# A change to a kernel

A Trainium2 kernel in raw Bass. Each change is traced through the code before it is run; then its result is given, and at the end why.

## The inputs

From the reference program:

~~~python
D_MODEL = 2048
BATCH = 1
SEQ = 256
DEPTH = 2
CHUNK = 64
N_MIXERS = 2
N_A = (DEPTH + N_MIXERS - 1) // N_MIXERS
N_B = DEPTH // N_MIXERS
A_HEADS = 16
A_HEAD_DIM = D_MODEL // A_HEADS
A_LEFT_CHUNKS = 8
A_PAD = A_LEFT_CHUNKS * CHUNK
A_BAND = (A_LEFT_CHUNKS + 1) * CHUNK
A_REL_CLIP = 128
B_HEADS = 8
B_QK_DIM = D_MODEL // (2 * B_HEADS)
B_V_DIM = 2 * B_QK_DIM
Q_BLOCK = 128
T5_BUCKETS = 32
T5_MAX_DIST = 128
D_FF = 4 * D_MODEL
EPS = 1e-6
NEG_INF = -1e30
kernel_name = "hybrid_chunkband_diffattn_sqrelu_trunk"
_drawn_inputs = setup_inputs
def setup_inputs(seed: int = 0) -> dict:
    key = jax.random.key(seed)
    ks = jax.random.split(key, 12)
    f32 = jnp.float32
    x = jax.random.normal(ks[0], (BATCH, SEQ, D_MODEL), f32)
    norm_g = 1.0 + 0.05 * jax.random.normal(ks[1], (DEPTH, 4, D_MODEL), f32)
    a_w_qkv = jax.random.normal(ks[2], (N_A, D_MODEL, 3 * D_MODEL), f32) * D_MODEL ** -0.5
    a_w_o = jax.random.normal(ks[3], (N_A, D_MODEL, D_MODEL), f32) * D_MODEL ** -0.5
    a_rel_bias = 0.5 * jax.random.normal(ks[4], (N_A, 2 * A_REL_CLIP + 1, A_HEADS), f32)
    b_w_qkv = jax.random.normal(ks[5], (N_B, D_MODEL, 3 * D_MODEL), f32) * D_MODEL ** -0.5
    b_w_o = jax.random.normal(ks[6], (N_B, D_MODEL, D_MODEL), f32) * D_MODEL ** -0.5
    b_lambda = 0.1 * jax.random.normal(ks[7], (N_B, 4, B_QK_DIM), f32)
    b_subln_g = 1.0 + 0.05 * jax.random.normal(ks[8], (N_B, B_V_DIM), f32)
    t5_bias = 0.5 * jax.random.normal(ks[9], (T5_BUCKETS, B_HEADS), f32)
    w_up = jax.random.normal(ks[10], (DEPTH, D_MODEL, D_FF), f32) * D_MODEL ** -0.5
    w_down = jax.random.normal(ks[11], (DEPTH, D_FF, D_MODEL), f32) * D_FF ** -0.5
    return {"x": x, "norm_g": norm_g, "a_w_qkv": a_w_qkv, "a_w_o": a_w_o,
            "a_rel_bias": a_rel_bias, "b_w_qkv": b_w_qkv, "b_w_o": b_w_o,
            "b_lambda": b_lambda, "b_subln_g": b_subln_g, "t5_bias": t5_bias,
            "w_up": w_up, "w_down": w_down}
def setup_inputs(seed=0):
    import zlib
    import numpy as np
    out = dict(_drawn_inputs(seed))
    spreads = {}
    factors = {}
    for name, (base, spread) in spreads.items():
        noise = np.random.default_rng([zlib.crc32(name.encode()), seed]).standard_normal(out[name].shape)
        drawn = base * np.exp(spread * noise) if base else spread * noise
        out[name] = jnp.asarray(drawn.astype(out[name].dtype))
    for name, factor in factors.items():
        out[name] = (out[name] * factor).astype(out[name].dtype)
    return out
~~~

## The kernel

This version passes the check below. Parts that the changes do not touch are left out, as marked.

~~~python
from contextlib import ExitStack
import math
import numpy as np
import concourse.bass as bass
from concourse import mybir
F32 = mybir.dt.float32
F32R = mybir.dt.float32r
ALU = mybir.AluOpType
ACT = mybir.ActivationFunctionType
AX_X = mybir.AxisListType.X
MULT, ADD, SUB, MAX = ALU.mult, ALU.add, ALU.subtract, ALU.max
P = 128
# ... lines 13 to 16 left out
NB = 512
SUBS = 8
SLOTS = 4
def t5_runs(buckets, lo, hi):
    half = buckets // 2
# ... lines 22 to 36 left out
def trunk_kernel(nc, x, norm_g, a_w_qkv, a_w_o, a_rel_bias, b_w_qkv, b_w_o, b_lambda,
                 b_subln_g, t5_bias, w_up, w_down, out):
    _, SEQ, D = x.shape
    DEPTH = norm_g.shape[0]
    F = w_up.shape[2]
    C = D // P
    T = SEQ // P
# ... lines 44 to 47 left out
    VB = b_subln_g.shape[1]
    GROUPS = F // D
    SCALE = float(P) ** -0.5
    LAMBDA_INIT = 0.8 - 0.6 * math.exp(-0.3 * 1)
    REL = SEQ + P - 1
    assert (D, SEQ, T, C, DEPTH) == (2048, 256, 2, 16, 2) and A_HEADS == 16 and B_HEADS == 8 and VB == 256
    LOGW = SEQ + P
    QH = NB // P
    QUADS = D // NB
    BQ = QH // 2
    O = 3 * QUADS
    MLP = O + 4
    PER_LAYER = MLP + 8 * GROUPS
# ... lines 61 to 73 stand in the diff
            return ctx.enter_context(nc.sbuf_tensor(name, shape, dt))
        def sem(name):
            return ctx.enter_context(nc.semaphore(name))
        raw = sb("raw", [P, SLOTS, 4, NB])
        w_hi = sb("w_hi", [P, SLOTS, 2, NB], F32R)
        w_lo = sb("w_lo", [P, SLOTS, 2, NB], F32R)
        h = sb("h", [P, T, D])
        xT = sb("xT", [P, C, 2, SEQ], F32R)
        xT_hi, xT_lo = xT[:, :, 0, :], xT[:, :, 1, :]
        oh_hi = sb("oh_hi", [P, C, SEQ], F32R)
        oh_lo = sb("oh_lo", [P, C, SEQ], F32R)
        with (nc.sbuf_tensor("qT", [P, QH, SEQ], F32) as qT,
              nc.sbuf_tensor("kT", [P, QH, SEQ], F32) as kT,
              nc.sbuf_tensor("v", [P, T, NB], F32) as v,
              nc.sbuf_tensor("s_sb", [P, 2, LOGW], F32) as s_sb,
              nc.sbuf_tensor("p_sb", [P, QH, LOGW], F32) as p_sb,
              nc.sbuf_tensor("ojunk", [P, T, VB], F32) as ojunk,
              nc.sbuf_tensor("on_sb", [P, T, VB], F32) as on_sb):
            pass
        y = sb("y", [P, T, D])
# ... lines 94 to 96 left out
        ybank = [rl[:, 2 * t:2 * t + 2, :].rearrange("p a b -> p (a b)") for t in range(T)]
# ... lines 98 to 100 left out
        gain = sb("gain", [P, D])
        gcol = sb("gcol", [P, 2 * DEPTH, C])
# ... lines 103 to 115 left out
        ssy = sb("ssy", [P, T, 4])
        ssh = sb("ssh", [P, T, BLOCKS])
        ss = sb("ss", [P, T])
        var = sb("var", [P, T])
        rstd = sb("rstd", [P, T])
        rpre = sb("rpre", [P, T])
        rq = sb("rq", [P, T])
# ... lines 123 to 127 left out
        banks = ctx.enter_context(nc.psum_tensor("banks", [P, 8, NB], F32))
        PS = [banks[:, n, :] for n in range(8)]
        TURN = PS[4:8]
        e_dram = [nc.dram_tensor(f"e{n}_dram", [A_HEADS, P, REL + 1], F32, kind="Internal").ap() for n in range(2)]
        landed = [sem(f"raw_landed{n}") for n in range(SLOTS)]
        hi_done = sem("hi_done")
# ... lines 134 to 139 stand in the diff
        gcol_done = sem("gcol_done")
# ... lines 141 to 146 stand in the diff
        e_made = sem("e_made")
        e_stored = sem("e_stored")
        bias_landed = sem("bias_landed")
        bias_used = sem("bias_used")
        ident_done = sem("ident_done")
# ... lines 152 to 155 left out
        h_done = sem("h_done")
# ... lines 157 to 166 left out
        hid_done = sem("hid_done")
# ... lines 168 to 183 left out
        o_split = sem("o_split")
# ... lines 185 to 187 left out
        out_done = sem("out_done")
# ... lines 189 to 192 left out
        up_w = [rows(w_up[n]) for n in range(DEPTH)]
        down_w = [rows(w_down[n]) for n in range(DEPTH)]
        def half_cols(t):
            return slice(0, SEQ) if t else slice(SEQ, LOGW)
        def at(plan, what, p):
            return [hd for hd, pos in enumerate(plan.get(what, [])) if pos == p]
        def plans(l):
            loop = dict(LOOP[l], L_BANK=(PS[6], PS[6] if l == 0 else PS[7]), T_BANK=PS[7] if l == 0 else PS[6],
                        O=PS[7], X_BANK=PS[6])
            end = dict(TAIL[l], L_BANK=(PS[6], PS[7]), T_BANK=PS[4], O=PS[5], X_BANK=PS[4])
# ... lines 203 to 209 left out
        def _(sp):
            def load(w, u, chunk, col, skip=0):
                for n in range(skip, SLOTS):
                    sp.wait_ge(lo_done, 8 * u + 2 * n + 2)
                    sp.dma_start(raw[:, n, :, :], w[:, bass.ds(chunk + 4 * n, 4), bass.ds(col, NB)]
                                 ).then_inc(landed[n], 16)
            for l in range(DEPTH):
# ... lines 217 to 222 stand in the diff
                    load(qkv_w[l], u0 + n, 0, n * D, skip=1 if l == n == 0 else 0)
                with sp.Fori(1, QUADS) as a:
                    for n in range(3):
                        load(qkv_w[l], u0 + 3 * a + n, 0, a * NB + n * D)
                for k in range(0, len(O_ORDER), 2):
                    n, s = O_ORDER[k]
                    slot = k // 2 % SLOTS
                    sp.wait_ge(lo_done, 8 * (u0 + O) + k + 2)
                    sp.dma_start(raw[:, slot, :, :], o_w[l][:, 2 * s:2 * s + 4, n * NB:(n + 1) * NB]
                                 ).then_inc(landed[slot], 16)
                with sp.Fori(0, GROUPS) as g:
                    with sp.Fori(0, 4) as i:
                        load(up_w[l], u0 + MLP + 8 * g + i, 0, g * D + i * NB)
# ... lines 236 to 244 stand in the diff
            def load_gain(n):
                if n:
                    pool.wait_ge(gain_used, 8 * n)
                pool.dma_start(gain[:, :], norm_g[n // 2, 1 + 2 * (n % 2), :].unsqueeze(0).to_broadcast([P, D])
                               ).then_inc(gain_landed, 16)
            def spread_bias(n, heads):
# ... lines 251 to 255 left out
                for hd in range(heads):
                    src = bass.AP(e_dram[n].tensor, hd * P * (REL + 1) + P - 1, [[REL, P], [1, SEQ]])
                    pool.dma_start(bias[:, hd, :], src).then_inc(bias_landed, 16)
# ... lines 259 to 299 left out
            power(7 + B_HEADS, rstd)
        @block.scalar
        def _(act):
            def split_hi(u, s, at_start=False):
                if at_start and s < 2:
                    act.wait_ge(landed[0] if s else w0_landed, 16)
                elif s % 2 == 0:
                    act.wait_ge(landed[s // 2], 16 * u + 16)
                act.wait_ge(sub_used, 8 * u + s + 1)
                act.activation(w_hi[:, s % SLOTS, :, :], raw[:, s // 2, 2 * (s % 2):2 * (s % 2) + 2, :],
                               ACT.Copy).then_inc(hi_done, 1)
            def split_ahead(u, p):
                split_hi(u + (p + AHEAD) // SUBS, (p + AHEAD) % SUBS)
            def unit_done(u):
                act.wait_ge(sub_used, 8 * u + 8 + SLOTS)
            def xT_split(n, q):
                if q == 0 and n == 0:
                    act.wait_ge(gcol_done, 1)
                act.wait_ge(tp_done, 8 * n + q + 1)
                for c in (2 * q, 2 * q + 1):
                    ins = act.activation(xT_hi[:, c, :], TURN[q % 4][:, (c % 2) * SEQ:(c % 2 + 1) * SEQ],
                                         ACT.Copy, scale=gcol[:, n, c:c + 1])
                ins.then_inc(xT_hi_done, 1)
# ... lines 323 to 329 stand in the diff
                for q in range(3):
                    xT_split(n, q)
            def entering(n, p):
                if 1 <= p <= 5:
                    xT_split(n, p + 2)
                if 1 <= p <= 4:
                    h_squares(n, p - 1)
            act.sem_inc(sub_used, SLOTS)
# ... lines 338 to 344 stand in the diff
                split_hi(0, q, at_start=True)
                xT_split(0, q)
            for l in range(DEPTH):
                u0 = l * PER_LAYER
                def attend_maps(plan, p, j0):
                    maps = 1 if l == 0 else 2
                    for hd in at(plan, "L", p):
                        for m in range(maps):
                            slot = maps * hd + m
                            act.wait_ge(max_done, j0 + slot + 1)
                            for t in range(T):
                                ins = act.activation(p_sb[:, slot, half_cols(t)], s_sb[:, slot % 2, half_cols(t)],
                                                     ACT.Exp, bias=nm[:, slot % 2, t:t + 1],
                                                     accum_out=rs[:, slot, t:t + 1])
                            ins.then_inc(probs_done, 1)
                def attend_heads(plan, p, n0, c0):
                    for hd in at(plan, "V", p):
                        n = n0 + hd
                        act.wait_ge(o_done, n + 1)
                        if l == 0:
                            act.activation(oh_hi[:, one(c0 + hd), :], plan["O"][:, 0:SEQ].unsqueeze(1), ACT.Copy
                                           ).then_inc(o_hi_done, 1)
                        else:
                            for t in range(T):
                                ins = act.activation(ojunk[:, t, :], plan["O"][:, t * VB:(t + 1) * VB], ACT.Square,
                                                     accum_out=ss[:, t:t + 1])
                            ins.then_inc(oss_done, 1)
                    for hd in at(plan, "X", p):
                        act.wait_ge(oT_done, n0 + hd + 1 - A_HEADS)
                        for e in range(VB // P):
                            ins = act.activation(oh_hi[:, one(c0 + 2 * hd + e), :],
                                                 plan["X_BANK"][:, e * SEQ:(e + 1) * SEQ].unsqueeze(1), ACT.Copy,
                                                 scale=gsubs[:, e:e + 1])
                        ins.then_inc(o_hi_done, 1)
# ... lines 379 to 382 left out
                def quad(a, attending):
                    u = u0 + 3 * a
                    for p in range(3 * SUBS):
# ... lines 386 to 391 left out
                        if p == Q_OUT:
                            unit_done(u)
                            if attending:
                                act.wait_ge(logits_done, A_HEADS * l + QH * a)
                            act.activation(qT[:, 0:2, :], PS[0][:, :].rearrange("p (a b) -> p a b", a=2), ACT.Copy
                                           ).then_inc(bank_free[0], 1)
                    unit_done(u + 2)
                    if not attending:
                        act.wait_ge(rstd_done, 1 + norms0)
                    act.activation(v[:, 0, :], PS[4][:, :], ACT.Copy, scale=rpre[:, 0:1]).then_inc(bank_free[0], 1)
# ... lines 402 to 405 left out
                    act.activation(lame[:, :], lamd[:, :], ACT.Exp).then_inc(lame_done, 1)
                quad(0, False)
                with act.Fori(1, QUADS) as a:
                    quad(a, True)
# ... lines 410 to 420 stand in the diff
                    if p < len(O_ORDER):
                        split_ahead(u0 + O, p)
                        attend_heads(end, p, heads0(l, QUADS - 1), QH * (QUADS - 1))
                        attend_maps(end, p, A_HEADS * l + QH * (QUADS - 1))
                enter(2 * l + 1)
                def up_out(g, n, p):
                    if p == 0:
                        unit_done(u0 + MLP + 8 * g + n)
                        b = 4 * (n % 2)
                        act.activation(cross[:, :, :], banks[:, b:b + 4, SEQ:NB], ACT.Copy).then_inc(cross_done, 1)
                    if p == 2:
                        act.wait_ge(relu_done, 4 * GROUPS * l + 4 * g + n + 1)
                        act.activation(oh_hi[:, 4 * n:4 * n + 4, :], rl[:, :, :], ACT.Square)
                        act.activation(sq[:, :, :], rl[:, :, :], ACT.Square).then_inc(sq_done, 1)
                def y_squares(n):
                    for t in range(T):
                        act.wait_ge(bank_free[t], u0 + PER_LAYER - 4 + n + 1 + 3)
                        if n:
                            act.wait_ge(y_squared, 16 * l + 8 + 2 * (n - 1) + t + 1)
                        act.activation(ybank[t], y[:, t, n * NB:(n + 1) * NB], ACT.Square,
                                       accum_out=ssy[:, t, n:n + 1]).then_inc(y_squared, 1)
                def group(g, first=False, last=False):
                    for n in range(8):
                        u = u0 + MLP + 8 * g + n
                        for p in range(SUBS):
                            if not last or l < DEPTH - 1 or n < 7 or p + AHEAD < SUBS:
                                split_ahead(u, p)
                            if first and n == 0:
                                entering(2 * l + 1, p)
                            if 1 <= n <= 4:
                                up_out(g, n - 1, p)
                            if last and n > 4 and p == 1:
                                y_squares(n - 5)
# ... lines 454 to 458 left out
                if l < DEPTH - 1:
                    enter(2 * l + 2)
        @block.vector
        def _(dve):
            steps = [0]
            def step(ins):
                ins.then_inc(order, 1)
# ... lines 466 to 469 left out
            def split_lo(u, s):
                dve.wait_ge(hi_done, 8 * u + s + 1)
                dve.tensor_tensor(w_lo[:, s % SLOTS, :, :], raw[:, s // 2, 2 * (s % 2):2 * (s % 2) + 2, :],
                                  w_hi[:, s % SLOTS, :, :].bitcast(F32), SUB).then_inc(lo_done, 1)
            def split_ahead(u, p):
                split_lo(u + (p + AHEAD) // SUBS, (p + AHEAD) % SUBS)
            def unit_done(u):
                dve.wait_ge(sub_used, 8 * u + 8 + SLOTS)
            def power(width, n):
                dve.tensor_scalar(var[:, :], ss[:, :], 1.0 / width, EPS, MULT, ADD).then_inc(var_done, 1)
                dve.wait_ge(rstd_done, n + 1)
# ... lines 481 to 491 stand in the diff
                        xT_lo[:, c, :], TURN[q % 4][:, (c % 2) * SEQ:(c % 2 + 1) * SEQ], gcol[:, n, c:c + 1],
                        xT_hi[:, c, :].bitcast(F32), MULT, SUB)
                ins.then_inc(xT_done, 1)
            def entering(n, p, last_block):
                if p == 0 and n:
                    update(n - 1, 3, last_block)
                if 1 <= p <= 5:
                    xT_split(n, p + 2)
                if p == 5:
                    dve.wait_ge(h_squared, 2 * BLOCKS * (n + 1))
                    after(step(dve.reduce_sum(ss[:, :], ssh[:, :, :], AX_X)))
                    power(D, norm_index(2 * n))
                    dve.tensor_scalar(rq[:, :], rpre[:, :], SCALE, None, MULT).then_inc(rq_done, 1)
            def spread_rstd(n):
                dve.wait_ge(rB_done, n + 1)
# ... lines 507 to 525 stand in the diff
                    update(n, k, last_block)
                if final:
                    update(n, 2, last_block)
                    update(n, 3, last_block)
                else:
                    xT_split(n + 1, 0)
                    update(n, 2, last_block)
                    xT_split(n + 1, 1)
                    xT_split(n + 1, 2)
            def y_end(t):
                return y[:, t, (BLOCKS - 1) * NB:D]
            def sq_end(t):
                return sbank[t]
# ... lines 539 to 544 stand in the diff
            for l in range(DEPTH):
                u0 = l * PER_LAYER
                maps = 1 if l == 0 else 2
                heads = A_HEADS if l == 0 else B_HEADS
                loop, end = plans(l)
                if l:
                    dve.wait_ge(misc_landed, 32)
                    for n in range(2):
                        ins = dve.tensor_tensor_reduce(out=lamj[:, n, :], in0=lam[:, 2 * n, :], in1=lam[:, 2 * n + 1, :],
                                                       scale=1.0, scalar=0.0, op0=MULT, op1=ADD,
                                                       accum_out=lamd[:, n:n + 1])
                    ins.then_inc(lam_done, 1)
                    step(dve.tensor_scalar(gsubs[:, :], gsub[:, :], 1.0 - LAMBDA_INIT, None, MULT))
                def soft_max(j, hd, slot, logits):
                    dve.wait_ge(logits_done, j + 1)
                    for t in (1, 0):
                        dve.scalar_tensor_tensor(s_sb[:, slot % 2, half_cols(t)], logits[:, half_cols(t)], rq[:, t:t + 1],
                                                 bias[:, one(hd), (1 - t) * P:SEQ], MULT, ADD
                                                 ).then_inc(biased, 1)
                    for n, t in enumerate((1, 0)):
                        dve.wait_ge(biased, 2 * j + n + 1)
                        ins = dve.reduce_max(mx[:, slot % 2, t:t + 1], s_sb[:, slot % 2, half_cols(t)], AX_X)
                    ins.then_inc(maxed, 1)
                    dve.wait_ge(maxed, j + 1)
                    dve.tensor_scalar(nm[:, slot % 2, :], mx[:, slot % 2, :], -1.0, None, MULT).then_inc(max_done, 1)
                def invert(j, slot):
                    dve.wait_ge(probs_done, j + 1)
                    dve.reciprocal(ri[:, slot, :], rs[:, slot, :]).then_inc(inverted, 1)
                    dve.wait_ge(inverted, j + 1)
                def normalise(j, slot, done):
                    invert(j, slot)
                    for t in range(T):
                        p = p_sb[:, slot, half_cols(t)]
                        ins = dve.tensor_scalar(p, p, ri[:, slot, t:t + 1], None, MULT)
                    ins.then_inc(done, 1)
                def attend(plan, p, j0, n0, b0, c0):
                    for hd in at(plan, "W", p):
                        n = n0 + hd - A_HEADS
                        dve.wait_ge(oss_done, n + 1)
                        dve.tensor_scalar(var[:, :], ss[:, :], 1.0 / VB, EPS, MULT, ADD).then_inc(var_done, 1)
                        dve.wait_ge(rstd_done, n + 6)
                        for t in range(T):
                            ins = dve.tensor_scalar(on_sb[:, t, :], plan["O"][:, t * VB:(t + 1) * VB],
                                                    rstd[:, t:t + 1], None, MULT)
                        ins.then_inc(on_done, 1)
                    for hd in at(plan, "V" if l == 0 else "X", p):
                        dve.wait_ge(o_hi_done, n0 + hd + 1)
                        if l == 0:
                            dve.tensor_tensor(oh_lo[:, one(c0 + hd), :], plan["O"][:, 0:SEQ].unsqueeze(1),
                                              oh_hi[:, one(c0 + hd), :].bitcast(F32), SUB).then_inc(o_split, 1)
                        else:
                            for e in range(VB // P):
                                c = one(c0 + 2 * hd + e)
                                dve.scalar_tensor_tensor(
                                    oh_lo[:, c, :], plan["X_BANK"][:, e * SEQ:(e + 1) * SEQ].unsqueeze(1),
                                    gsubs[:, e:e + 1], oh_hi[:, c, :].bitcast(F32), MULT, SUB).then_inc(o_split, 1)
                    for hd in at(plan, "N", p):
                        if l == 0:
                            normalise(j0 + hd, hd, attn_done)
                        else:
# ... lines 605 to 611 left out
                            for t in range(T):
                                p0, p1 = (p_sb[:, m, half_cols(t)] for m in (m0, m0 + 1))
                                ins = dve.scalar_tensor_tensor(p0, p1, ri[:, m0 + 1, t:t + 1], p0, MULT, ADD)
                            ins.then_inc(attn_done, 1)
                    for hd in at(plan, "L", p):
                        for m in range(maps):
                            slot = maps * hd + m
                            if plan is end and hd and l:
                                dve.wait_ge(probs_done, j0 + slot - 1)
                            soft_max(j0 + slot, b0 + hd, slot, plan["L_BANK"][slot % 2])
                def quad(a, attending):
                    u = u0 + 3 * a
                    for p in range(3 * SUBS):
# ... lines 625 to 632 left out
                        if p == Q_OUT:
                            unit_done(u)
                            if attending:
                                dve.wait_ge(logits_done, A_HEADS * l + QH * a)
                            dve.tensor_copy(qT[:, 2:4, :], PS[1][:, :].rearrange("p (a b) -> p a b", a=2)
                                            ).then_inc(bank_free[1], 1)
                        if p == K_OUT:
                            unit_done(u + 1)
                            dve.wait_ge(bank_free[0], u + 1 + 3)
                            for b in range(2):
                                dve.tensor_tensor(kT[:, 2 * b:2 * b + 2, :],
                                                  PS[2 + b][:, :].rearrange("p (a b) -> p a b", a=2),
                                                  rB[:, :].unsqueeze(1).to_broadcast([P, 2, SEQ]), MULT
                                                  ).then_inc(bank_free[b], 1)
                    unit_done(u + 2)
                    dve.tensor_scalar(v[:, 1, :], PS[5][:, :], rpre[:, 1:2], None, MULT).then_inc(bank_free[1], 1)
# ... lines 649 to 651 left out
                mask = step(dve.memset(bias[0:CHUNK, 0:heads, SEQ - CHUNK:SEQ], NEG_INF))
                after(mask)
                if l:
                    dve.wait_ge(lame_done, 1)
                    after(step(dve.tensor_tensor(neglam[:, :], lame[:, 1:2], lame[:, 0:1], SUB)))
# ... lines 657 to 676 stand in the diff
                                dve.sem_inc(bank_free[t], 1)
                    if p < len(O_ORDER):
# ... lines 679 to 685 stand in the diff
                        unit_done(u0 + MLP + 8 * g + n)
                        dve.wait_ge(cross_done, m + 1)
                        b = 4 * (n % 2)
                        dve.tensor_tensor(cross[:, :, :], banks[:, b:b + 4, 0:SEQ], cross[:, :, :], ADD
                                          ).then_inc(summed, 1)
                        dve.wait_ge(summed, m + 1)
                        for b in range(2):
                            dve.sem_inc(bank_free[b], 1)
                        dve.scalar_tensor_tensor(rl[:, :, :], cross[:, :, :], 0.0,
                                                 rB[:, :].unsqueeze(1).to_broadcast([P, 4, SEQ]), MAX, MULT
                                                 ).then_inc(relu_done, 1)
                    if p == 3:
                        dve.wait_ge(sq_done, m + 1)
# ... lines 699 to 707 stand in the diff
                        else:
                            dve.tensor_tensor(part, part, PS[2 * n + t], ADD).then_inc(bank_free[t], 1)
                def gained(n, dest, halves=range(T)):
                    for t in halves:
                        dve.tensor_tensor(dest(t), y[:, t, n * NB:(n + 1) * NB], gain[:, n * NB:(n + 1) * NB], MULT
                                          ).then_inc(gain_used, 1)
                def group(g, first=False, last=False):
                    for n in range(8):
                        u = u0 + MLP + 8 * g + n
                        for p in range(SUBS):
                            if not last or l < DEPTH - 1 or n < 7 or p + AHEAD < SUBS:
                                split_ahead(u, p)
                            if first and n == 0:
                                entering(2 * l + 1, p, y_end)
                            if 1 <= n <= 4:
                                up_out(g, n - 1, p)
                            if n > 4 and p == 0:
                                down_out(g, n - 5, first)
                            if last and n > 4 and p == 3:
                                if n == 5:
                                    dve.wait_ge(gain_landed, 16 * (2 * l + 2))
                                dve.wait_ge(y_squared, 16 * l + 8 + 2 * (n - 4))
# ... lines 730 to 736 stand in the diff
                group(GROUPS - 1, last=True)
                for t in range(T):
                    dve.wait_ge(bank_free[t], u0 + PER_LAYER + 3)
                post_norm(2 * l + 1, sq_end, l == DEPTH - 1, lambda t: gained(3, sq_end, (t,)))
        @block.tensor
        def _(pe):
            def take(u, s):
                pe.wait_ge(lo_done, 8 * u + s + 1 + SUBS)
            def turned(u, s, pair, ready, need):
                take(u, s)
                pe.wait_ge(ready, need)
                for c in (2 * s, 2 * s + 1):
                    for m in range(4):
                        acc = PS[2 * pair + m // 2][:, (m % 2) * SEQ:(m % 2 + 1) * SEQ]
                        hi = w_hi[:, s % SLOTS, c % 2, m * P:(m + 1) * P]
                        lo = w_lo[:, s % SLOTS, c % 2, m * P:(m + 1) * P]
                        pe.matmul(acc, hi, xT_hi[:, c, :], start=(c == 0 and m % 2 == 0), stop=False,
                                  skip_group_check=True)
                        pe.matmul(acc, hi, xT_lo[:, c, :], start=False, stop=False, skip_group_check=True)
                        ins = pe.matmul(acc, lo, xT_hi[:, c, :], start=False, stop=(c == C - 1),
                                        skip_group_check=True)
                ins.then_inc(sub_used, 1)
            def turned_wide(u, s, k, ready, need):
                take(u, s)
                pe.wait_ge(ready, need)
                for c in (2 * s, 2 * s + 1):
                    for m in range(4):
                        hi = w_hi[:, s % SLOTS, c % 2, m * P:(m + 1) * P]
                        lo = w_lo[:, s % SLOTS, c % 2, m * P:(m + 1) * P]
                        pe.matmul(PS[4 * k + m], hi, xT[:, c, :, :].rearrange("p a b -> p (a b)"), start=(c == 0),
                                  stop=False, skip_group_check=True)
# ... lines 768 to 792 stand in the diff
                    pe.wait_ge(xT_done, 8 * n + q - 3)
                for c in (2 * q, 2 * q + 1):
                    for t in range(T):
                        at_col = (c % 2) * SEQ + t * P
                        ins = pe.transpose(TURN[q % 4][:, at_col:at_col + P], h[:, t, c * P:(c + 1) * P], ident[:, :])
                ins.then_inc(tp_done, 1)
            def entering(n, p):
                for q in range(3) if p == 0 else [p + 2] if p <= 5 else []:
                    turn_h(n, q)
                if p == 7:
                    pe.wait_ge(rstd_done, norms[n] + 1)
                    pe.wait_ge(xT_done, 8 * (n + 1))
                    for t in range(T):
                        ins = pe.matmul(TURN[3][:, t * P:(t + 1) * P], rpre[:, t:t + 1].to_broadcast([P, P]),
                                        ident[:, :], start=True, stop=True)
                    ins.then_inc(rB_done, 1)
# ... lines 809 to 811 left out
            for n in range(2 * DEPTH):
                ins = pe.transpose(PS[3][:, n * C:(n + 1) * C], g_rows[:, n, :], ident[0:C, 0:C])
            ins.then_inc(g_turned, 1)
            for l in range(DEPTH):
                u0 = l * PER_LAYER
                maps = 1 if l == 0 else 2
                loop, end = plans(l)
                def attend(plan, p, j0, n0, u_free):
                    drain = plan is end
                    for hd in at(plan, "X", p):
                        pe.wait_ge(on_done, n0 + hd + 1 - A_HEADS)
                        if drain:
                            pe.wait_ge(pT_copied, n0 + 2)
                            if hd:
                                pe.wait_ge(o_split, A_HEADS + 2 * (n0 + hd - A_HEADS) + 1)
                        for e in range(VB // P):
                            for t in range(T):
                                ins = pe.transpose(plan["X_BANK"][:, e * SEQ + t * P:e * SEQ + (t + 1) * P],
                                                   on_sb[:, t, e * P:(e + 1) * P], ident[:, :])
                        ins.then_inc(oT_done, 1)
                    for hd in at(plan, "V", p):
# ... lines 833 to 835 left out
                        pT, acc = pT_sb[:, hd % 2, :], plan["O"]
                        if l == 0:
                            if drain and hd:
                                pe.wait_ge(o_split, n0 + hd + 1)
                            cols = slice(hd * P, (hd + 1) * P)
# ... lines 841 to 843 left out
                        else:
                            if drain and hd:
                                pe.wait_ge(on_done, n0 + hd - A_HEADS)
                            cols = slice(hd * VB, (hd + 1) * VB)
# ... lines 848 to 851 left out
                    for hd in at(plan, "T", p):
# ... lines 853 to 857 left out
                        elif l == 0:
                            pe.wait_ge(o_split, n0 + hd + 1)
                        for to, src in ((0, SEQ), (P, 0), (2 * P, P)):
                            ins = pe.transpose(plan["T_BANK"][:, to:to + P], p_sb[:, maps * hd, src:src + P],
                                               ident[:, :])
                        ins.then_inc(pT_done, 1)
                    for hd in at(plan, "L", p):
                        if hd == 0:
                            banks_read(u_free - 1)
                        if hd == 0 if l == 0 else not drain or hd == 0:
                            pe.wait_ge(o_split, 1 + (n0 + hd if l == 0 else A_HEADS + 2 * (n0 + hd - A_HEADS)))
                        for m in range(maps):
                            slot = maps * hd + m
                            acc = plan["L_BANK"][slot % 2]
                            if drain and slot >= 2:
                                pe.wait_ge(max_done, j0 + slot - 1)
                            pe.matmul(acc[:, 0:SEQ], qT[:, slot, P:SEQ], kT[:, slot, :], start=True, stop=True)
                            pe.matmul(acc[:, SEQ:LOGW], qT[:, slot, 0:P], kT[:, slot, 0:P], start=True, stop=True
                                      ).then_inc(logits_done, 1)
                def quad(a, attending):
                    u = u0 + 3 * a
                    for p in range(3 * SUBS):
                        n, s = p // SUBS, p % SUBS
# ... lines 881 to 888 left out
                        else:
                            straight(u + n, s, n, xT_done, 16 * l + s + 1, xT_hi, xT_lo)
                quad(0, False)
                with pe.Fori(1, QUADS) as a:
                    quad(a, True)
                for p, (n, s) in enumerate(O_ORDER):
                    a = QUADS - 1
# ... lines 896 to 902 stand in the diff
                            entering(2 * l + 1, SUBS * enter + s)
                        if s == 0:
                            banks_read(u - 1)
# ... lines 906 to 926 stand in the diff
    import numpy as _np
    import concourse.bacc as _bacc
    from concourse import mybir as _mybir
    from concourse.bass_utils import run_bass_kernel_spmd as _run
# ... lines 931 to 941 left out
~~~

## The check

Each version is built for the chip and then run in the instruction-level simulator with its race detector on. The run must end, and the outputs must be finite and agree with the reference within bounds. A version can fail by a data race, a semaphore race, a deadlock, NaN or inf, wrong values, a read of memory that it has not written, or a refusal by the build. The simulator fills memory that was never written with NaN and refuses most reads of bytes that still belong to an earlier tile.

## Change 1, to the kernel above

~~~diff
--- before.py
+++ after.py
@@ -61,13 +61,14 @@
     LOOP = [dict(L=[0, 4, 8, 12], N=[1, 5, 9, 13], T=[3, 7, 11, 15], V=[5, 9, 13, 17]),
             dict(L=[0, 10], N=[2, 12], T=[4, 14], V=[6, 16], W=[7, 17], X=[9, 19])]
     TAIL = [dict(L=[0, 2, 5, 7], N=[1, 3, 6, 8], T=[3, 5, 8, 10], V=[5, 7, 10, 11]),
-            dict(L=[0, 3], N=[1, 5], T=[4, 7], V=[5, 8], W=[6, 9], X=[8, 11])]
+            dict(L=[0, 3], N=[1, 5], T=[4, 7], V=[6, 8], W=[7, 10], X=[9, 12])]
     O_ORDER = ([(0, s) for s in range(6)] + [(1, s) for s in range(6)] + [(0, 6), (0, 7), (1, 6), (1, 7)]
                + [(n, s) for n in (2, 3) for s in range(SUBS)])
     O_ENDS = [O_ORDER.index((n, SUBS - 1)) + 1 for n in range(4)]
     Q_OUT, K_OUT = 14, 16
     AHEAD = 3
     BLOCKS = D // NB
+    UPDATES = 2 * BLOCKS + 2
     ctx = ExitStack()
     with ctx:
         def sb(name, shape, dt=F32):
@@ -134,6 +135,7 @@
         lo_done = sem("lo_done")
         sub_used = sem("sub_used")
         bank_free = [sem("bank0_free"), sem("bank1_free")]
+        x_start_landed = sem("x_start_landed")
         x_landed = [sem(f"x{n}_landed") for n in range(BLOCKS)]
         g_landed = sem("g_landed")
         g_turned = sem("g_turned")
@@ -141,6 +143,7 @@
         w0_landed = sem("w0_landed")
         gain_landed = sem("gain_landed")
         gain_used = sem("gain_used")
+        half_taken = sem("half_taken")
         y_squared = sem("y_squared")
         misc_landed = sem("misc_landed")
         tab_landed = sem("tab_landed")
@@ -217,6 +220,9 @@
                 u0 = l * PER_LAYER
                 if l == 0:
                     for half, landing in enumerate((w0_landed, landed[0])):
+                        cols = slice(half * 2 * P, (half + 1) * 2 * P)
+                        sp.dma_start(h[:, :, cols], x[0, :, cols].rearrange("(t p) d -> p t d", p=P)
+                                     ).then_inc(x_landed[0] if half else x_start_landed, 16)
                         sp.dma_start(raw[:, 0, 2 * half:2 * half + 2, :], qkv_w[0][:, 2 * half:2 * half + 2, 0:NB]
                                      ).then_inc(landing, 16)
                 for n in range(3):
@@ -236,9 +242,10 @@
                     with sp.Fori(0, 4) as i:
                         load(down_w[l], u0 + MLP + 4 + 8 * g + i, g * C, i * NB)
             for n in range(BLOCKS):
-                sp.wait_ge(h_done, 2 * BLOCKS * (2 * DEPTH - 1) + 2 * n + 2)
-                sp.dma_start(out[0, :, n * NB:(n + 1) * NB].rearrange("(t p) d -> p t d", p=P),
-                             h[:, :, n * NB:(n + 1) * NB]).then_inc(out_done, 16)
+                for t0, t1 in ((0, T),) if n < BLOCKS - 1 else [(t, t + 1) for t in range(T)]:
+                    sp.wait_ge(h_done, UPDATES * (2 * DEPTH - 1) + 2 * n + t1 + 2)
+                    sp.dma_start(out[0, t0 * P:t1 * P, n * NB:(n + 1) * NB].rearrange("(t p) d -> p t d", p=P),
+                                 h[:, t0:t1, n * NB:(n + 1) * NB]).then_inc(out_done, 16)
             sp.wait_ge(out_done, 16 * BLOCKS)
         @block.gpsimd
         def _(pool):
@@ -323,7 +330,7 @@
             def h_squares(n, k):
                 for t in range(T):
                     if n:
-                        act.wait_ge(h_done, 2 * BLOCKS * (n - 1) + 2 * k + t + 1)
+                        act.wait_ge(h_done, UPDATES * (n - 1) + 2 * k + t + 3)
                     act.activation(y[:, t, k * NB:(k + 1) * NB], h[:, t, k * NB:(k + 1) * NB], ACT.Square,
                                    accum_out=ssh[:, t, k:k + 1]).then_inc(h_squared, 1)
             def enter(n):
@@ -338,7 +345,7 @@
             act.sem_inc(bank_free[0], 3)
             act.dma_start(g_rows, norm_g.rearrange("l (j k) (c p) -> k c (l j) p", k=2, p=P)[0]
                           ).then_inc(g_landed, 16)
-            for n in range(BLOCKS):
+            for n in range(1, BLOCKS):
                 act.dma_start(h[:, :, n * NB:(n + 1) * NB], x[0, :, n * NB:(n + 1) * NB].rearrange(
                     "(t p) d -> p t d", p=P)).then_inc(x_landed[n], 16)
             for q in range(3):
@@ -410,11 +417,14 @@
                 for p in range(len(O_ORDER) + 1):
                     for n in range(4):
                         if O_ENDS[n] == p:
-                            act.wait_ge(sub_used, 8 * (u0 + O) + p + SLOTS)
                             for t in range(T):
+                                if n == 3 and t == 0:
+                                    act.wait_ge(half_taken, 2 * l + 1)
+                                else:
+                                    act.wait_ge(sub_used, 8 * (u0 + O) + p + SLOTS)
                                 if n:
                                     act.wait_ge(y_squared, 16 * l + 2 * (n - 1) + t + 1)
-                                if t:
+                                if t and n < 3:
                                     act.wait_ge(gain_used, 16 * l + 2 * n + 1)
                                 act.activation(ybank[t], PS[2 * (n % 2) + t], ACT.Square, accum_out=ssy[:, t, n:n + 1]
                                                ).then_inc(y_squared, 1)
@@ -481,11 +491,6 @@
             def norm_index(n):
                 return n if n < 5 else n + B_HEADS
             def xT_split(n, q):
-                if q == 0 and n == 0:
-                    dve.wait_ge(g_turned, 1)
-                    dve.tensor_copy(gcol[:, :, :], PS[3][:, 0:2 * DEPTH * C].rearrange("p (n c) -> p n c", c=C)
-                                    ).then_inc(gcol_done, 1)
-                    dve.wait_ge(gcol_done, 1)
                 dve.wait_ge(xT_hi_done, 8 * n + q + 1)
                 for c in (2 * q, 2 * q + 1):
                     ins = dve.scalar_tensor_tensor(
@@ -507,19 +512,17 @@
                 dve.tensor_copy(rB[:, :], TURN[3][:, 0:SEQ]).then_inc(rB_copied, 1)
                 dve.wait_ge(rB_copied, n + 1)
             def update(n, k, last_block):
-                for t in range(T):
-                    cols = slice(k * NB, (k + 1) * NB)
-                    src = y[:, t, cols] if k < BLOCKS - 1 else last_block(t)
-                    dve.scalar_tensor_tensor(h[:, t, cols], src, rstd[:, t:t + 1], h[:, t, cols], MULT, ADD
-                                             ).then_inc(h_done, 1)
-            def post_norm(n, last_block, final=False, last_gained=None):
-                if last_gained:
-                    last_gained(0)
+                for c0, c1 in ((0, NB // 2), (NB // 2, NB)) if k == 0 else ((k * NB, (k + 1) * NB),):
+                    for t in range(T):
+                        src = y[:, t, c0:c1] if k < BLOCKS - 1 else last_block(t)
+                        dve.scalar_tensor_tensor(h[:, t, c0:c1], src, rstd[:, t:t + 1], h[:, t, c0:c1], MULT, ADD
+                                                 ).then_inc(h_done, 1)
+            def post_norm(n, last_block, final, last_gained):
+                last_gained(0)
                 dve.wait_ge(y_squared, 8 * (n + 1))
                 after(step(dve.reduce_sum(ss[:, :], ssy[:, :, :], AX_X)))
                 dve.tensor_scalar(var[:, :], ss[:, :], 1.0 / D, EPS, MULT, ADD).then_inc(var_done, 1)
-                if last_gained:
-                    last_gained(1)
+                last_gained(1)
                 dve.wait_ge(rstd_done, norm_index(2 * n + 1) + 1)
                 dve.wait_ge(gain_used, 8 * (n + 1))
                 for k in range(2):
@@ -539,6 +542,10 @@
             dve.sem_inc(lo_done, SUBS)
             dve.sem_inc(bank_free[1], 3)
             dve.sem_inc(o_split, 1)
+            dve.wait_ge(g_turned, 1)
+            dve.tensor_copy(gcol[:, :, :], PS[3][:, 0:2 * DEPTH * C].rearrange("p (n c) -> p n c", c=C)
+                            ).then_inc(gcol_done, 1)
+            dve.wait_ge(gcol_done, 1)
             for q in range(3):
                 split_lo(0, q)
                 xT_split(0, q)
@@ -657,20 +664,22 @@
                     after(step(dve.tensor_scalar(neglam[:, :], neglam[:, :], LAMBDA_INIT, None, SUB)))
                 with dve.Fori(1, QUADS) as a:
                     quad(a, True)
+                def o_gained(n, t):
+                    dve.tensor_tensor(y[:, t, n * NB:(n + 1) * NB], PS[2 * (n % 2) + t], gain[:, n * NB:(n + 1) * NB],
+                                      MULT).then_inc(gain_used, 1)
                 for p in range(len(O_ORDER) + 1):
                     if p == O_ENDS[0]:
                         if l == 0:
                             dve.wait_ge(max_done, A_HEADS)
                             dve.sem_inc(bias_used, 1)
                         dve.wait_ge(gain_landed, 16 * (2 * l + 1))
-                    for n in range(4):
+                    for n in range(3):
                         if O_ENDS[n] == p:
                             dve.wait_ge(sub_used, 8 * (u0 + O) + p + SLOTS)
                             for t in (1, 0):
                                 if t == 0:
                                     dve.wait_ge(y_squared, 16 * l + 2 * n + 1)
-                                dve.tensor_tensor(y[:, t, n * NB:(n + 1) * NB], PS[2 * (n % 2) + t],
-                                                  gain[:, n * NB:(n + 1) * NB], MULT).then_inc(gain_used, 1)
+                                o_gained(n, t)
                             for t in range(T):
                                 dve.wait_ge(gain_used, 16 * l + 2 * n + 2 - t)
                                 dve.wait_ge(y_squared, 16 * l + 2 * n + t + 1)
@@ -679,7 +688,12 @@
                         split_ahead(u0 + O, p)
                         a = QUADS - 1
                         attend(end, p, A_HEADS * l + QH * a, heads0(l, a), (QH // maps) * a, QH * a)
-                post_norm(2 * l, y_end)
+                def last_gained(t):
+                    dve.wait_ge(y_squared, 16 * l + 6 + t + 1)
+                    o_gained(3, t)
+                    dve.wait_ge(gain_used, 16 * l + 6 + t + 1)
+                    dve.sem_inc(bank_free[t], 1)
+                post_norm(2 * l, y_end, False, last_gained)
                 def up_out(g, n, p):
                     m = 4 * GROUPS * l + 4 * g + n
                     if p == 0:
@@ -699,9 +713,12 @@
                         c = slice(4 * n, 4 * n + 4)
                         dve.tensor_tensor(oh_lo[:, c, :], sq[:, :, :], oh_hi[:, c, :].bitcast(F32), SUB
                                           ).then_inc(hid_done, 1)
-                def down_out(g, n, first):
-                    unit_done(u0 + MLP + 8 * g + 4 + n)
+                def down_out(g, n, first, last=False):
                     for t in range(T):
+                        if last and t == 0:
+                            dve.wait_ge(half_taken, 2 * l + 2)
+                        else:
+                            unit_done(u0 + MLP + 8 * g + 4 + n)
                         part = y[:, t, n * NB:(n + 1) * NB]
                         if first:
                             dve.tensor_copy(part, PS[2 * n + t]).then_inc(bank_free[t], 1)
@@ -730,7 +747,7 @@
                                 gained(n - 5, lambda t: y[:, t, (n - 5) * NB:(n - 4) * NB])
                         if first and n == 0:
                             spread_rstd(2 * l + 1)
-                    down_out(g, 3, first)
+                    down_out(g, 3, first, last)
                 group(0, first=True)
                 with dve.Fori(1, GROUPS - 1) as g:
                     group(g)
@@ -768,25 +785,29 @@
                         ins = pe.matmul(PS[4 * k + m][:, 0:SEQ], lo, xT_hi[:, c, :], start=False, stop=(c == C - 1),
                                         skip_group_check=True)
                 ins.then_inc(sub_used, 1)
-            def straight(u, s, pair, ready, need, hi, lo, turn=None):
+            def straight(u, s, pair, ready, need, hi, lo, turn=None, last=False):
                 slot = (s if turn is None else turn) % SLOTS
                 take(u, s if turn is None else turn)
                 pe.wait_ge(ready, need)
-                for c in (2 * s, 2 * s + 1):
-                    for t in range(T):
-                        acc = PS[2 * pair + t][:, :]
-                        tok = slice(t * P, (t + 1) * P)
-                        pe.matmul(acc, hi[:, c, tok], w_hi[:, slot, c % 2, :], start=(c == 0), stop=False)
-                        pe.matmul(acc, hi[:, c, tok], w_lo[:, slot, c % 2, :], start=False, stop=False)
-                        ins = pe.matmul(acc, lo[:, c, tok], w_hi[:, slot, c % 2, :], start=False,
-                                        stop=(c == C - 1))
+                chunks = (2 * s, 2 * s + 1)
+                for c, t in [(c, t) for t in range(T) for c in chunks] if last else [
+                        (c, t) for c in chunks for t in range(T)]:
+                    acc = PS[2 * pair + t][:, :]
+                    tok = slice(t * P, (t + 1) * P)
+                    pe.matmul(acc, hi[:, c, tok], w_hi[:, slot, c % 2, :], start=(c == 0), stop=False)
+                    pe.matmul(acc, hi[:, c, tok], w_lo[:, slot, c % 2, :], start=False, stop=False)
+                    ins = pe.matmul(acc, lo[:, c, tok], w_hi[:, slot, c % 2, :], start=False, stop=(c == C - 1))
+                    if last and (c, t) == (C - 1, 0):
+                        ins.then_inc(half_taken, 1)
                 ins.then_inc(sub_used, 1)
             def banks_read(n):
                 for b in range(2):
                     pe.wait_ge(bank_free[b], n + 3)
             def turn_h(n, q):
                 if n:
-                    pe.wait_ge(h_done, 2 * BLOCKS * (n - 1) + 2 * (q // 2) + 2)
+                    pe.wait_ge(h_done, UPDATES * (n - 1) + (2 * (q // 2) + 4 if q else 2))
+                elif q < 2:
+                    pe.wait_ge(x_landed[0] if q else x_start_landed, 16)
                 elif q % 2 == 0:
                     pe.wait_ge(x_landed[q // 2], 16)
                 if q >= 4:
@@ -896,7 +917,8 @@
                     attend(end, p, A_HEADS * l + QH * a, heads0(l, a), u0 + O)
                     if s == 0:
                         banks_read(u0 + O + n - (2 if n < 2 else 1))
-                    straight(u0 + O, s, n % 2, o_split, 16 * l + 2 * s + 3, oh_hi, oh_lo, turn=p)
+                    straight(u0 + O, s, n % 2, o_split, 16 * l + 2 * s + 3, oh_hi, oh_lo, turn=p,
+                             last=p == len(O_ORDER) - 1)
                 def up_unit(u, k, enter=None):
                     for s in range(SUBS):
                         if enter is not None:
@@ -906,21 +928,25 @@
                             if enter:
                                 pe.wait_ge(rB_copied, 2 * l + 2)
                         turned_wide(u, s, k, xT_done, 16 * l + 8 + s + 1)
-                def downs(g):
+                def downs(g, last=False):
                     for n in range(4):
                         u = u0 + MLP + 8 * g + 4 + n
                         for s in range(SUBS):
                             if s == 0:
                                 banks_read(u - 1)
-                            straight(u, s, n, hid_done, 4 * GROUPS * l + 4 * g + s // 2 + 1, oh_hi, oh_lo)
+                            straight(u, s, n, hid_done, 4 * GROUPS * l + 4 * g + s // 2 + 1, oh_hi, oh_lo,
+                                     last=last and (n, s) == (3, SUBS - 1))
                 for n in range(4):
                     up_unit(u0 + MLP + n, n % 2, n if n < 2 else None)
                 downs(0)
-                with pe.Fori(1, GROUPS) as g:
+                def group(g, last=False):
                     with pe.Fori(0, 2) as i:
                         for k in range(2):
                             up_unit(u0 + MLP + 8 * g + 2 * i + k, k)
-                    downs(g)
+                    downs(g, last)
+                with pe.Fori(1, GROUPS - 1) as g:
+                    group(g)
+                group(GROUPS - 1, last=True)
 _INS = ["x", "norm_g", "a_w_qkv", "a_w_o", "a_rel_bias", "b_w_qkv", "b_w_o", "b_lambda", "b_subln_g", "t5_bias",
         "w_up", "w_down"]
 def kernel(**inputs):
~~~

### Trace

1. Hunks in order.
   - TAIL for layer 1 moves V, W and X. `UPDATES = 10` is added.
   - Semaphores `x_start_landed` and `half_taken` are added.
   - SP loads `h` columns 0:512 in two halves.
   - The output store for n=3 is split by t, on `out_done`, with new `h_done` thresholds.
   - ACT: `h_squares` thresholds change, x loads start at n=1, and the last O square waits on `half_taken`.
   - DVE: the `gcol` copy moves earlier, `update` k=0 splits into halves, `post_norm` always takes `last_gained`, o-gain n=3 moves there, and `down_out` gets `last`.
   - PE: `straight` gets a t-major `last` order, `turn_h` gets new waits, and the final group is peeled.

2. Layer-1 tail: are banks or buffers reused too early?
   - T is 4, 7. V is 6, 8. W is 7, 10. X is 9, 12. T uses PS[4], O is PS[5], X uses PS[4].
   - PE V of head 1 at p=8 waits `on_done` for head 0, which DVE produces at p=7. That needs `oss_done` from ACT at p=6, after PE's V at p=6.
   - Head 1's W at p=10 overwrites `on_sb`. DVE's X at p=9 has already waited `o_hi_done`, which follows `oT_done`, so PE's reads are over.
   - PE X of head 1 waits `o_split` 16+2*7+1 = 31. The seed of 1, 16 heads of layer 0 and 14 increments from seven heads of layer 1 give 31.
   - The bank is free then.

3. Can the tail deadlock the projection?
   - O_ORDER puts (0,6) at p=12 and needs `o_split` 16+12+3 = 31, met by X at p=9. (0,7) at p=13 needs 33, met by DVE's X at p=12.
   - On DVE that follows the split of sub 15. ACT makes that split after PE finishes sub 11. PE runs X at p=12 before its matmuls of p=12.
   - No cycle appears. The first y write, at O_ENDS[0]=14, waits for subs through 13, so the aliased attention tensors are finished. The left-out T waits keep the same order of V0, T1, V1.

4. Start loads.
   - Half 0 writes `h` columns 0:256 and increments `x_start_landed`. Half 1 writes 256:512 and increments `x_landed[0]`.
   - PE q=0 reads 0:256 after the first, q=1 reads 256:512 after the second, and q=2 waits `x_landed[1]`.
   - ACT's `h_squares(0,0)` has no load wait of its own, but `xT_split(0,3)` before it waits `tp_done` 4, which follows both halves. At p=4 the split of q=6 covers `x_landed[3]`.

5. `gcol` moved: who writes PS[3] first?
   - PE transposes `g_rows` into it and increments `g_turned`. DVE waits 1, copies, increments `gcol_done` and waits for that.
   - ACT still waits `gcol_done` before its first scale. Later PE writes to PS[3] follow `xT_done`, hence the copy. The lines before the g transposes (809-811) are left out; nothing printed makes `g_turned` need `lo_done`.

6. `h_done` counts, base 10(n-1).
   - `update` k=0 posts half0/t0=1, half0/t1=2, half1/t0=3, half1/t1=4. k=1 gives 5, 6, k=2 gives 7, 8, and k=3 gives 9, 10.
   - ACT waits 2k+t+3: 3, 4, then 10 for k=3, t=1. It also overwrites y, whose update reads are over at those counts.
   - PE waits 2 for q=0, 4 for q=1, 6 for q=2 and 3, and 10 for q=6 and 7.
   - Output waits above 30 are 4, 6, 8, then 9 and 10. Each matches its slice.

7. Last O sub, p=31. Could ACT read a bank PE still writes?
   - The `last` order runs c=14, 15 for t=0 into PS[2], increments `half_taken`, then t=1 into PS[3]. Matmuls complete in order.
   - ACT takes PS[2] at `half_taken` 2l+1, and takes PS[3] only after `sub_used` 8(u0+O)+36.
   - DVE reads PS[2] after `y_squared` 16l+7 and PS[3] after 16l+8, so ACT and DVE never share a bank × quadrant.
   - `gain_used` goes 16l+7 for t=0 and 16l+8 for t=1, matching `16 * l + 6 + t + 1`. `bank_free` still receives one increment per t.

8. Last down unit.
   - `half_taken` gains one at O and one in the last group, so 2l+2 is unique. DVE adds PS[6] while PE writes PS[7], then `unit_done` guards t=1.
   - `banks_read` requires both bank semaphores, so an early `bank_free[0]` alone releases nothing on PE.
   - PE's `Fori(1, GROUPS - 1)` covers g=1, 2. The peeled call is g=3, the same total as before.

9. `out_done` counts.
   - The loop is `for t0, t1 in ((0, T),) if n < BLOCKS - 1 else [(t, t + 1) for t in range(T)]`. n=0, 1, 2 issue one DMA each. n=3 issues (0,1) and (1,2). That is five DMAs of 16, or 80.
   - The line after it is still `sp.wait_ge(out_done, 16 * BLOCKS)`, which waits for 64. Before the change four DMAs gave exactly 64, so only all of them could meet it.
   - Does anything order the five completions? SP waits only on `h_done` between issues, never on `out_done`.
   - The Trainium skill's DMA page says completion is not FIFO per issuing engine, and that increments from DMAs in flight on one semaphore can fill another's count.
   - So 64 can be four whole DMAs of any choice, or a mix such as 14+14+12+12+12. The final wait no longer proves that any particular store landed, and no later wait on `out_done` is printed.

10. Weighing.
   - Steps 2 to 8 close on their waits. The riskiest of those accesses, ACT reading PS[2] while PE finishes PS[3], is closed by `half_taken`.
   - Step 9 stays open on every schedule: unordered increments total 80 against a wait of 64. Values in the store may well be right, because the data is correct when issued, so the expected failure is the detector's report of an ambiguous wait. The remaining doubt is whether the detector objects to a final wait with nothing behind it. The forecast is a semaphore race on `out_done`.

Verdict before the run: it fails with a semaphore race (chance of passing: 22 in 100).

### Result

The version failed with a semaphore race.

~~~text
SemaphoreRace: SP (I-15322) waits for semaphore $165 out_done >= 64, which can be met by SP (I-655) (incremented it to 16), SP (I-657) (incremented it to 32), SP (I-659) (incremented it to 48), SP (I-661) (incremented it to 64) and also by SP (I-657) (incremented it to 32), SP (I-659) (incremented it to 48), SP (I-661) (incremented it to 64), SP (I-663) (incremented it to 80): on hardware the wait may pass after either.
~~~

## Trying a fix

Step 9 found this fault. The message's `out_done` >= 64 is its `sp.wait_ge(out_done, 16 * BLOCKS)`, and I-655 to I-663 are its five stores, reaching 80. A repair can make the final wait count all five: 16 * (BLOCKS + 1), since only the last block is split by t.

~~~diff
--- before.py
+++ after.py
@@ -247,5 +247,5 @@
                     sp.dma_start(out[0, t0 * P:t1 * P, n * NB:(n + 1) * NB].rearrange("(t p) d -> p t d", p=P),
                                  h[:, t0:t1, n * NB:(n + 1) * NB]).then_inc(out_done, 16)
-            sp.wait_ge(out_done, 16 * BLOCKS)
+            sp.wait_ge(out_done, 16 * (BLOCKS - 1 + T))
         @block.gpsimd
         def _(pool):
~~~

With BLOCKS = 4 and T = 2 the wait becomes 80, the sum of three whole stores and two half stores, so no subset can meet it and it cannot ask for more than arrives. Both the count and the end are then safe. The remaining risk is a second fault hidden behind this one, in the moved attention steps, the `half_taken` order or the `h_done` counts; steps 2 to 8 found those closed, though some lines are left out. Chance of passing: 85 in 100.

The patched version passed the check.

The run confirms that with a final wait of 80 no race, deadlock or wrong value shows in the simulator; the patched version was not run on a chip. The patch cures the fault. It keeps the split of the last block and gives up no overlap between the stores, since SP still waits on `out_done` only once, after all five are issued. The printed lines show no other wait on `out_done` to mend.

## Why change 1 failed

The rule that decides is that a wait on a semaphore shared by DMAs in flight proves that they landed only if it needs all their increments. It comes from the Trainium skill's DMA page, which step 9 cites. Equality of total and wait protected these lines before. On a chip the failing version's wait for 64 could pass before some store has landed; whether the end of the kernel would still let it finish is not settled here.

The trace in hindsight. The forecast of the trace was right, and step 9 decided it. Step 3 rests on left-out lines where it says the "left-out T waits keep the same order", and step 5 leaves open what stands before the transposes of `g_rows`. The first result settles step 10's doubt: the detector does object to a final wait with no later access printed behind it. The patched version differs from the failing one only in that wait, so the places closed in steps 2 to 8 passed in the simulator. That settles nothing about the chip.

To carry over. When a change splits one DMA of a loop into several that increment the same semaphore, recount the increments issued before each wait on that semaphore, the last wait included, and compare them with its count. A wait below that total, with the DMAs in flight together, does not show which of them landed.
